# A change to a kernel

A Trainium2 kernel in Tile. Each change is traced through the code before it is run; then its result is given, and at the end why.

## The reference

~~~python
import numpy as np
def setup_inputs():
    batch, seq, hidden, n_heads = (16, 512, 768, 12)
    head_dim = hidden // n_heads
    return {'x': np.random.randn(batch, seq, hidden).astype(np.float32), 'weight': np.random.randn(hidden, hidden).astype(np.float32), 'cos': np.random.randn(seq, head_dim).astype(np.float32), 'sin': np.random.randn(seq, head_dim).astype(np.float32), 'n_heads': n_heads}
def reference(x: np.ndarray, weight: np.ndarray, cos: np.ndarray, sin: np.ndarray, n_heads: int) -> np.ndarray:
    batch, seq, hidden = x.shape
    head_dim = hidden // n_heads
    y = np.matmul(x, weight)
    y = y.reshape(batch, seq, n_heads, head_dim)
    y1, y2 = (y[..., :head_dim // 2].copy(), y[..., head_dim // 2:].copy())
    cos_exp = cos[np.newaxis, :, np.newaxis, :].copy()
    sin_exp = sin[np.newaxis, :, np.newaxis, :].copy()
    cos1, cos2 = (cos_exp[..., :head_dim // 2].copy(), cos_exp[..., head_dim // 2:].copy())
    sin1, sin2 = (sin_exp[..., :head_dim // 2].copy(), sin_exp[..., head_dim // 2:].copy())
    out1 = y1 * cos1 - y2 * sin1
    out2 = y2 * cos2 + y1 * sin2
    out = np.concatenate([out1, out2], axis=-1)
    return out.reshape(batch, seq, hidden).astype(np.float32)
import numpy as _np_drawn
_drawn = setup_inputs
def setup_inputs():
    _np_drawn.random.seed(54217700)
    return _drawn()
~~~

## The kernel

This version passes the check below.

~~~python
from contextlib import ExitStack
import numpy as np
import concourse.bass as bass
import concourse.tile as tile
from concourse import mybir
from concourse.bass import ds, ts
from concourse._compat import with_exitstack
FP32 = mybir.dt.float32
FP16 = mybir.dt.float16
MULT = mybir.AluOpType.mult
ADD = mybir.AluOpType.add
@with_exitstack
def kernel_body(
    ctx: ExitStack,
    tc: tile.TileContext,
    x: bass.AP,
    weight: bass.AP,
    cos: bass.AP,
    sin: bass.AP,
    n_heads: int,
    out: bass.AP,
):
    nc = tc.nc
    P = nc.NUM_PARTITIONS
    B, S, H = x.shape
    NH = int(n_heads)
    D = H // NH
    HD = D // 2
    NKT = H // P
    NMB = B * S // P
    SB = S // P
    NSPLIT = [(0, 512), (512, H - 512)]
    HALVES = [(0, H // 2), (H // 2, H // 2)]
    FIRST = 3
    AHEAD = 8
    xf = x.rearrange("b s h -> (b s) h")
    of = out.rearrange("b s h -> (b s) h")
    konst = ctx.enter_context(tc.tile_pool(name="konst", bufs=1))
    ident = konst.tile([P, P], FP16)
    cos_sb = konst.tile([P, SB, D], FP32)
    tee_sb = konst.tile([P, SB, D], FP32)
    w_raw = konst.tile([P, NKT, H], FP32)
    w_sb = konst.tile([P, NKT, H], FP16)
    xpool = ctx.enter_context(tc.tile_pool(name="xpool", bufs=AHEAD + 3))
    cpool = ctx.enter_context(tc.tile_pool(name="cpool", bufs=4))
    tpool = ctx.enter_context(tc.tile_pool(name="tpool", bufs=FIRST + 2))
    rpool = ctx.enter_context(tc.tile_pool(name="rpool", bufs=4))
    opool = ctx.enter_context(tc.tile_pool(name="opool", bufs=5))
    pt_pool = ctx.enter_context(tc.tile_pool(name="pt", bufs=2, space=bass.MemoryType.PSUM))
    py_pool = ctx.enter_context(tc.tile_pool(name="py", bufs=3, space=bass.MemoryType.PSUM))
    xss, x16, xTT, psys, ovs = {}, {}, {}, {}, {}
    def copy(eng, o, i_):
        if eng is nc.scalar:
            eng.copy(out=o, in_=i_)
        else:
            eng.tensor_copy(out=o, in_=i_)
    def load(i):
        xss[i] = xpool.tile([P, H], FP32, tag="xs", name="xs")
        nc.sync.dma_start(out=xss[i], in_=xf[ts(i, P), :])
    wv = weight.rearrange("(kt p) n -> p kt n", p=P)
    def load_w(kt):
        nc.sync.dma_start(out=w_raw[:, kt], in_=wv[:, kt])
    def cast_w(kt):
        nc.vector.tensor_copy(out=w_sb[:, kt], in_=w_raw[:, kt])
    def cast(i, eng):
        x16[i] = cpool.tile([P, H], FP16, tag="xc", name="xc")
        copy(eng, x16[i], xss.pop(i))
    def transpose(i, eng):
        xc = x16.pop(i)
        pt = pt_pool.tile([P, NKT, P], FP16, tag="pt", name="pt")
        for kt in range(NKT):
            nc.tensor.transpose(pt[:, kt, :], xc[:, ts(kt, P)], ident)
        xTT[i] = tpool.tile([P, NKT, P], FP16, tag="xT", name="xT")
        copy(eng, xTT[i], pt)
    def mm(i, kt, parts=NSPLIT):
        if i not in psys:
            psys[i] = py_pool.tile([P, 2, 512], FP32, tag="psy", name="psy").rearrange(
                "p b n -> p (b n)"
            )
        for noff, nsz in parts:
            nc.tensor.matmul(
                psys[i][:, ds(noff, nsz)],
                xTT[i][:, kt, :],
                w_sb[:, kt, ds(noff % H, nsz)],
                start=(kt == 0),
                stop=(kt == NKT - 1),
            )
    def rope(i, c0, n, ps, add_eng):
        sb = i % SB
        nh = n // D
        tv = rpool.tile([P, H], FP32, tag="tv", name="tv")[:, :n]
        qv = rpool.tile([P, H], FP32, tag="qv", name="qv")[:, :n]
        nc.vector.tensor_tensor(
            out=tv.rearrange("p (h d) -> p h d", d=D),
            in0=ps.rearrange("p (h d) -> p h d", d=D),
            in1=cos_sb[:, sb, :].unsqueeze(1).broadcast_to((P, nh, D)),
            op=MULT,
        )
        nc.vector.tensor_tensor(
            out=qv.rearrange("p (h t d) -> p h t d", t=2, d=HD),
            in0=ps.rearrange("p (h t d) -> p h t d", t=2, d=HD)[:, :, ::-1, :],
            in1=tee_sb[:, sb, :].rearrange("p (t d) -> p t d", t=2)
            .unsqueeze(1).broadcast_to((P, nh, 2, HD)),
            op=MULT,
        )
        ov = ovs[i]
        add_eng.tensor_tensor(out=ov[:, ds(c0, n)], in0=tv, in1=qv, op=ADD)
    def rope_whole(i):
        ovs[i] = opool.tile([P, H], FP32, tag="ov", name="ov")
        rope(i, 0, H, psys.pop(i)[:, 0:H], nc.gpsimd)
    def store(i):
        nc.scalar.dma_start(out=of[ts(i, P), :], in_=ovs.pop(i))
    id_dram = nc.inline_tensor(np.eye(P, dtype=np.float16), name="identity")
    nc.scalar.dma_start(out=ident, in_=id_dram.ap())
    load(0)
    load_w(0)
    load_w(1)
    load(1)
    load_w(2)
    nc.scalar.dma_start(out=cos_sb, in_=cos.rearrange("(sb p) d -> p sb d", p=P))
    nc.scalar.dma_start(out=tee_sb, in_=sin.rearrange("(sb p) d -> p sb d", p=P))
    load_w(3)
    load(2)
    load_w(4)
    load_w(5)
    for i in range(FIRST, AHEAD):
        load(i)
    cast(0, nc.vector)
    transpose(0, nc.vector)
    for kt in (0, 1):
        cast_w(kt)
        mm(0, kt)
    cast(1, nc.scalar)
    transpose(1, nc.scalar)
    mm(1, 0)
    mm(1, 1)
    for kt in (2, 3):
        cast_w(kt)
        mm(0, kt)
        mm(1, kt)
    cast(2, nc.scalar)
    transpose(2, nc.scalar)
    nc.vector.tensor_scalar_mul(
        out=tee_sb[:, :, 0:HD], in0=tee_sb[:, :, 0:HD], scalar1=-1.0
    )
    for kt in range(4):
        mm(2, kt)
    for kt in (4, 5):
        cast_w(kt)
        if kt == 5:
            cast(3, nc.scalar)
            transpose(3, nc.scalar)
        for i in range(FIRST):
            mm(i, kt)
            if kt == 5:
                rope_whole(i)
                xTT.pop(i)
    cast(4, nc.scalar)
    for i in range(FIRST, NMB):
        if i + AHEAD - FIRST < NMB:
            load(i + AHEAD - FIRST)
        if i + 2 < NMB:
            cast(i + 2, nc.scalar) if i + 2 > 4 else None
        if i + 1 < NMB:
            transpose(i + 1, nc.scalar)
        if i < NMB - 1:
            for kt in range(NKT):
                mm(i, kt)
            rope_whole(i)
            store(i - 3)
    i = NMB - 1
    ovs[i] = opool.tile([P, H], FP32, tag="ov", name="ov")
    for n, (c0, sz) in enumerate(HALVES):
        for kt in range(NKT):
            if i not in psys:
                psys[i] = py_pool.tile([P, 2, 512], FP32, tag="psy", name="psy")
            nc.tensor.matmul(
                psys[i][:, n, 0:sz],
                xTT[i][:, kt, :],
                w_sb[:, kt, ds(c0, sz)],
                start=(kt == 0),
                stop=(kt == NKT - 1),
            )
    for j in range(NMB - 4, NMB - 1):
        store(j)
    for n, (c0, sz) in enumerate(HALVES):
        rope(i, c0, sz, psys[i][:, n, 0:sz], nc.vector)
        nc.sync.dma_start(out=of[ts(i, P), ds(c0, sz)], in_=ovs[i][:, ds(c0, sz)])
_INS = ['x', 'weight', 'cos', 'sin', 'n_heads']
_OUTS = [((16, 512, 768), 'float32')]
_NUMBERS = {'n_heads': 12}
def kernel(**inputs):
    import numpy as _np
    import concourse.bacc as _bacc
    import concourse.tile as _tile
    from concourse import mybir as _mybir
    from concourse.bass_utils import run_bass_kernel_spmd as _run
    nc = _bacc.Bacc("TRN2", target_bir_lowering=False, num_devices=1)
    arrays, args = {}, []
    for name in _INS:
        if name in _NUMBERS:
            args.append(_NUMBERS[name])
            continue
        a = _np.ascontiguousarray(inputs[name])
        if a.dtype.kind in "iu":
            a = a.astype(_np.int64)
        arrays[f"in_{name}_dram"] = a
        args.append(nc.dram_tensor(f"in_{name}_dram", a.shape, _mybir.dt.from_np(a.dtype), kind="ExternalInput").ap())
    for i, (shape, dtype) in enumerate(_OUTS):
        dt = _mybir.dt.from_np(_np.dtype(dtype))
        args.append(nc.dram_tensor(f"out_{i}_dram", shape, dt, kind="ExternalOutput").ap())
    with _tile.TileContext(nc) as tc:
        kernel_body(tc, *args)
    r = _run(nc, [arrays], core_ids=[0])
    got = tuple(r.results[0][f"out_{i}_dram"] for i in range(len(_OUTS)))
    return got[0]
~~~

## The check

Each version is built for the chip and then run in the instruction-level simulator with its race detector on. The run must end, and the outputs must be finite and agree with the reference within bounds. A version can fail by a data race, a semaphore race, a deadlock, NaN or inf, wrong values, a read of memory that it has not written, or a refusal by the build. The simulator fills memory that was never written with NaN and refuses most reads of bytes that still belong to an earlier tile. Tile gives a tile its slot at its first write; tiles of one tag take their slots in the order in which the code first writes them, while other ready work may be reordered; a deadlock over slots is found when the kernel is built. The race detector takes semaphore waits and drains, with what follows from them, as order. Queue order serves between TensorE's matmuls and transposes, except in the row-tile case below; on another engine it does not order a compute instruction's write after an earlier compute instruction's read, whatever the distance. It also counts as data races, when nothing orders them, two engines on one PSUM bank and 32-partition quadrant, reads included; two matmuls from different row tiles of one tiling mode into one bank and quadrant; and two Pool instructions in which different Q7 cores both read or both write the same 16 partitions, the cores being counted from each operand's start partition. A wait on an engine's compute instruction covers its earlier compute instructions. Most reads of SBUF or PSUM bytes last written under another tensor's name are refused, padding included.

## Change 1, to the kernel above

~~~diff
--- before.py
+++ after.py
@@ -26,65 +26,73 @@
     NH = int(n_heads)
     D = H // NH
     HD = D // 2
-    NKT = H // P
+    R = 32
+    NQ = P // R
+    KQ = H // NQ
+    NT = KQ // (2 * R)
     NMB = B * S // P
     SB = S // P
     NSPLIT = [(0, 512), (512, H - 512)]
     HALVES = [(0, H // 2), (H // 2, H // 2)]
-    FIRST = 3
-    AHEAD = 8
-    xf = x.rearrange("b s h -> (b s) h")
     of = out.rearrange("b s h -> (b s) h")
     konst = ctx.enter_context(tc.tile_pool(name="konst", bufs=1))
-    ident = konst.tile([P, P], FP16)
     cos_sb = konst.tile([P, SB, D], FP32)
     tee_sb = konst.tile([P, SB, D], FP32)
-    w_raw = konst.tile([P, NKT, H], FP32)
-    w_sb = konst.tile([P, NKT, H], FP16)
-    xpool = ctx.enter_context(tc.tile_pool(name="xpool", bufs=AHEAD + 3))
-    cpool = ctx.enter_context(tc.tile_pool(name="cpool", bufs=4))
-    tpool = ctx.enter_context(tc.tile_pool(name="tpool", bufs=FIRST + 2))
+    w_raw = konst.tile([P, NT, 2, H], FP32)
+    w_sb = konst.tile([P, NT, 2, H], FP16)
+    xpool = ctx.enter_context(tc.tile_pool(name="xpool", bufs=3))
+    cpool = ctx.enter_context(tc.tile_pool(name="cpool", bufs=2))
+    tpool = ctx.enter_context(tc.tile_pool(name="tpool", bufs=2))
     rpool = ctx.enter_context(tc.tile_pool(name="rpool", bufs=4))
     opool = ctx.enter_context(tc.tile_pool(name="opool", bufs=5))
-    pt_pool = ctx.enter_context(tc.tile_pool(name="pt", bufs=2, space=bass.MemoryType.PSUM))
-    py_pool = ctx.enter_context(tc.tile_pool(name="py", bufs=3, space=bass.MemoryType.PSUM))
+    py_pool = ctx.enter_context(tc.tile_pool(name="py", bufs=4, space=bass.MemoryType.PSUM))
+    NJ = S // R
     xss, x16, xTT, psys, ovs = {}, {}, {}, {}, {}
-    def copy(eng, o, i_):
-        if eng is nc.scalar:
-            eng.copy(out=o, in_=i_)
+    def load(b, j0=0, nj=NJ):
+        if b not in xss:
+            xss[b] = xpool.tile([P, NJ, KQ], FP32, tag="xs", name="xs")
+        for q in range(NQ):
+            nc.sync.dma_start(
+                out=xss[b][ts(q, R), j0 : j0 + nj, :],
+                in_=x[b, ds(j0 * R, nj * R), ts(q, KQ)].rearrange("(j r) k -> r j k", r=R),
+            )
+    def load_w(t):
+        for q in range(NQ):
+            nc.scalar.dma_start(
+                out=w_raw[ts(q, R), t],
+                in_=weight[ds(q * KQ + t * 2 * R, 2 * R), :].rearrange(
+                    "(r e) n -> r e n", e=2
+                ),
+            )
+    def prepare(b, j0=0, nj=NJ, eng=None):
+        if b not in x16:
+            x16[b] = cpool.tile([P, NJ, KQ], FP16, tag="xc", name="xc")
+            xTT[b] = tpool.tile([P, NT, NJ, 2 * R], FP16, tag="xT", name="xT")
+        src, mid = xss[b][:, j0 : j0 + nj], x16[b][:, j0 : j0 + nj]
+        if eng is nc.vector:
+            nc.vector.tensor_copy(out=mid, in_=src)
         else:
-            eng.tensor_copy(out=o, in_=i_)
-    def load(i):
-        xss[i] = xpool.tile([P, H], FP32, tag="xs", name="xs")
-        nc.sync.dma_start(out=xss[i], in_=xf[ts(i, P), :])
-    wv = weight.rearrange("(kt p) n -> p kt n", p=P)
-    def load_w(kt):
-        nc.sync.dma_start(out=w_raw[:, kt], in_=wv[:, kt])
-    def cast_w(kt):
-        nc.vector.tensor_copy(out=w_sb[:, kt], in_=w_raw[:, kt])
-    def cast(i, eng):
-        x16[i] = cpool.tile([P, H], FP16, tag="xc", name="xc")
-        copy(eng, x16[i], xss.pop(i))
-    def transpose(i, eng):
-        xc = x16.pop(i)
-        pt = pt_pool.tile([P, NKT, P], FP16, tag="pt", name="pt")
-        for kt in range(NKT):
-            nc.tensor.transpose(pt[:, kt, :], xc[:, ts(kt, P)], ident)
-        xTT[i] = tpool.tile([P, NKT, P], FP16, tag="xT", name="xT")
-        copy(eng, xTT[i], pt)
-    def mm(i, kt, parts=NSPLIT):
+            nc.scalar.copy(out=mid, in_=src)
+        nc.vector.transpose(
+            out=xTT[b][:, :, j0 : j0 + nj].bitcast(FP32).rearrange("p t j r -> p j t r"),
+            in_=mid.bitcast(FP32).rearrange("p j (t r) -> p j t r", t=NT),
+        )
+    def mm(i, t, parts=NSPLIT):
+        b, g = divmod(i, SB)
         if i not in psys:
             psys[i] = py_pool.tile([P, 2, 512], FP32, tag="psy", name="psy").rearrange(
                 "p b n -> p (b n)"
             )
-        for noff, nsz in parts:
-            nc.tensor.matmul(
-                psys[i][:, ds(noff, nsz)],
-                xTT[i][:, kt, :],
-                w_sb[:, kt, ds(noff % H, nsz)],
-                start=(kt == 0),
-                stop=(kt == NKT - 1),
-            )
+        xT = xTT[b].rearrange("p t j (r e) -> p t j r e", e=2)
+        for e in range(2):
+            for noff, nsz in parts:
+                nc.tensor.matmul(
+                    psys[i][:, ds(noff, nsz)],
+                    xT[:, t, ts(g, NQ), :, e],
+                    w_sb[:, t, e, ds(noff, nsz)],
+                    start=(t == 0 and e == 0),
+                    stop=(t == NT - 1 and e == 1),
+                )
     def rope(i, c0, n, ps, add_eng):
         sb = i % SB
         nh = n // D
@@ -110,81 +118,57 @@
         rope(i, 0, H, psys.pop(i)[:, 0:H], nc.gpsimd)
     def store(i):
         nc.scalar.dma_start(out=of[ts(i, P), :], in_=ovs.pop(i))
-    id_dram = nc.inline_tensor(np.eye(P, dtype=np.float16), name="identity")
-    nc.scalar.dma_start(out=ident, in_=id_dram.ap())
-    load(0)
-    load_w(0)
-    load_w(1)
-    load(1)
-    load_w(2)
+    for g in range(SB):
+        load(0, g * NQ, NQ)
+        if g < NT:
+            load_w(g)
     nc.scalar.dma_start(out=cos_sb, in_=cos.rearrange("(sb p) d -> p sb d", p=P))
     nc.scalar.dma_start(out=tee_sb, in_=sin.rearrange("(sb p) d -> p sb d", p=P))
-    load_w(3)
+    load(1)
     load(2)
-    load_w(4)
-    load_w(5)
-    for i in range(FIRST, AHEAD):
-        load(i)
-    cast(0, nc.vector)
-    transpose(0, nc.vector)
-    for kt in (0, 1):
-        cast_w(kt)
-        mm(0, kt)
-    cast(1, nc.scalar)
-    transpose(1, nc.scalar)
-    mm(1, 0)
-    mm(1, 1)
-    for kt in (2, 3):
-        cast_w(kt)
-        mm(0, kt)
-        mm(1, kt)
-    cast(2, nc.scalar)
-    transpose(2, nc.scalar)
+    for g in range(NT):
+        prepare(0, g * NQ, NQ, nc.scalar)
+        for e in range(2):
+            nc.vector.tensor_copy(out=w_sb[:, g, e], in_=w_raw[:, g, e])
+        for t in range(g):
+            mm(g, t)
+        for i in range(g + 1):
+            mm(i, g)
     nc.vector.tensor_scalar_mul(
         out=tee_sb[:, :, 0:HD], in0=tee_sb[:, :, 0:HD], scalar1=-1.0
     )
-    for kt in range(4):
-        mm(2, kt)
-    for kt in (4, 5):
-        cast_w(kt)
-        if kt == 5:
-            cast(3, nc.scalar)
-            transpose(3, nc.scalar)
-        for i in range(FIRST):
-            mm(i, kt)
-            if kt == 5:
-                rope_whole(i)
-                xTT.pop(i)
-    cast(4, nc.scalar)
-    for i in range(FIRST, NMB):
-        if i + AHEAD - FIRST < NMB:
-            load(i + AHEAD - FIRST)
-        if i + 2 < NMB:
-            cast(i + 2, nc.scalar) if i + 2 > 4 else None
-        if i + 1 < NMB:
-            transpose(i + 1, nc.scalar)
-        if i < NMB - 1:
-            for kt in range(NKT):
-                mm(i, kt)
-            rope_whole(i)
-            store(i - 3)
+    prepare(0, NT * NQ, NQ, nc.scalar)
+    for i in range(NT):
+        rope_whole(i)
+    for i in range(NT, NMB - 1):
+        b, g = divmod(i, SB)
+        if g == 0 and b + 2 < B:
+            load(b + 2)
+        if b + 1 < B:
+            prepare(b + 1, g * NQ, NQ)
+        for t in range(NT):
+            mm(i, t)
+        rope_whole(i)
+        store(i - 3)
     i = NMB - 1
     ovs[i] = opool.tile([P, H], FP32, tag="ov", name="ov")
+    ps = py_pool.tile([P, 2, 512], FP32, tag="psy", name="psy")
+    b, g = divmod(i, SB)
+    xT = xTT[b].rearrange("p t j (r e) -> p t j r e", e=2)
     for n, (c0, sz) in enumerate(HALVES):
-        for kt in range(NKT):
-            if i not in psys:
-                psys[i] = py_pool.tile([P, 2, 512], FP32, tag="psy", name="psy")
-            nc.tensor.matmul(
-                psys[i][:, n, 0:sz],
-                xTT[i][:, kt, :],
-                w_sb[:, kt, ds(c0, sz)],
-                start=(kt == 0),
-                stop=(kt == NKT - 1),
-            )
+        for t in range(NT):
+            for e in range(2):
+                nc.tensor.matmul(
+                    ps[:, n, 0:sz],
+                    xT[:, t, ts(g, NQ), :, e],
+                    w_sb[:, t, e, ds(c0, sz)],
+                    start=(t == 0 and e == 0),
+                    stop=(t == NT - 1 and e == 1),
+                )
     for j in range(NMB - 4, NMB - 1):
         store(j)
     for n, (c0, sz) in enumerate(HALVES):
-        rope(i, c0, sz, psys[i][:, n, 0:sz], nc.vector)
+        rope(i, c0, sz, ps[:, n, 0:sz], nc.vector)
         nc.sync.dma_start(out=of[ts(i, P), ds(c0, sz)], in_=ovs[i][:, ds(c0, sz)])
 _INS = ['x', 'weight', 'cos', 'sin', 'n_heads']
 _OUTS = [((16, 512, 768), 'float32')]
~~~

### Trace

1. The hunks, with P=128, R=32, NQ=4, KQ=192, NT=3, NJ=16, SB=4, NMB=64.
- Constants and pools: `ident`, `pt_pool` and the TensorE transposes go. `w_raw`/`w_sb` become [128,3,2,768]. `xs` has 3 slots, `xc` 2, `xT` 2, `psy` 4.
- `load`: one `xs` tile [128,16,192] per batch, four DMAs by quadrant.
- `load_w`: now on the scalar queue, four DMAs into `w_raw[ts(q,R), t]`.
- `prepare`: cast into `xc`, then `nc.vector.transpose` on fp32 views into `xT` [128,3,16,64].
- `mm`: two `e` passes, with a strided 3-D stationary operand.
- Prologue, main loop and tail are rewritten for batches. `rope` and `store` are unchanged.

2. Space. PSUM: `psy` is 2 banks, times 4 slots gives 8 banks, exactly all of them, and no other PSUM pool remains. SBUF per partition in bytes:
- `cos_sb` and `tee_sb`: 2048
- `w_raw`: 18432
- `w_sb`: 9216
- `xs`: 3×12288
- `xc`: 2×6144
- `xT`: 2×6144
- `tv` and `qv`: 8×3072
- `ov`: 5×3072

The total is about 131 KB, far below 208 KiB.

3. Layout of x. `load` puts `x[b, j*32+r, q*192+k]` at `xs[q*32+r, j, k]`. The partition comes from dim 0 of the SBUF side, and runs are 768 contiguous bytes. After the cast and `bitcast(FP32)`, a row has 96 words, split `(t r)` as 3×32. Word (t,c) holds k = t*64+2c and t*64+2c+1.

4. The transpose. The Trainium skill, "VectorE: DVE Perf Modes", states that the DVE transposes independent 32×32 blocks, SBUF to SBUF. Input and output are both walked as `p j t r`, 32 words innermost, shape [128,4,3,32]. Each (quadrant, j, t) block swaps r and c. So `xT[q*32+c, t, j, 2r+e]` = `x[b, j*32+r, q*192+t*64+2c+e]`. The output view has strides j=32, t=512, r=1 words, three free dims, all inside the partition.

5. Does the weight follow the same permutation? `load_w` reads rows `q*KQ + t*2*R + (2r+e)` into partition q*32+r, slot (t,e). That is row q*192+t*64+2c+e for partition q*32+c, the k of step 4. The six (t,e) matmuls over 128 partitions cover all 768 rows once. The stationary columns `ts(g,NQ), :` give m = (j−4g)*32+r, which is sequence row g*128+m. With i = 4b+g this matches `sb = i % SB` and `of[ts(i,P)]`.

6. Do packed fp16 pairs survive as fp32? The word's exponent is the odd element's 5 exponent bits plus its top 3 mantissa bits. All ones would need an fp16 inf or NaN, which randn data does not give. A zero exponent needs an odd element below about 2^-17, roughly 6e-6 of 3.1M odd elements, so about 20 words are fp32 subnormals. Whether the transpose flushes them, the Trainium skill does not say. An fp32-to-fp32 move has no cast, so the printed lines give no loss. A flush would zero about 20 x values and show as wrong values.

7. Is the stationary operand legal? `xT[:, t, ts(g,NQ), :, e]` has dims [step 64, 4] and [step 2, 32], which together form one step-2 walk of 128 columns. For e=1 it starts 2 bytes past a word boundary. The Trainium skill, "SBUF — State Buffer", asks only element-size alignment. The Trainium skill, "TensorE: Matmul & The Clock Gate", allows a column step from −1,023 to 1,024 on the fast weight path. K=128, M=128 and N of 512, 256 or 384 each fit one bank, and both inputs are fp16.

8. Prologue accumulation order.
- g=0: `mm(0,0)`.
- g=1: `mm(1,0)`, `mm(0,1)`, `mm(1,1)`.
- g=2: `mm(2,0)`, `mm(2,1)`, `mm(0,2)`, `mm(1,2)`, `mm(2,2)`.

Each block gets t=0,1,2 once, in order, and `w_sb[:, t]` is cast in trip g=t before use. `start` falls on the first matmul of each bank, since the two parts lie in different banks. Three `psy` tiles are live of four, and different live tiles never share a bank. The tail uses bank n per half.

9. Is every `xT` slice written before it is read? Batch 0: j 0–11 in the prologue, and j 12–15 by `prepare(0, NT*NQ, NQ)` before `mm(3, ·)`. In the main loop at i=4b+g, `prepare(b+1, 4g, 4)` runs. For b≥1, g takes 0..3, so batches 2..15 are fully prepared: i=4..7 fills batch 2, and i=56..59 fills batch 15.

10. Batch 1 is prepared only while b=0. The loop is `range(NT, NMB - 1)`, so it starts at i=3, which is b=0, g=3. The only call is `prepare(1, 12, 4)`. The prologue calls `prepare` with batch 0 alone. So `xTT[1]` is allocated, but only j=12..15 are written. At i=4 (b=1, g=0), `mm(4,0)` reads `xT[:, 0, 0:4, :, 0]` of `xTT[1]`, and no line writes those bytes. The same holds for i=5 and i=6. `xTT[1]` is the second tile of a two-slot tag, so its slot is fresh. This is a read of never-written SBUF on every schedule. The build traces it, because the key exists and the tile has a first write.

11. Loads. `load(1)` and `load(2)` come in the prologue. i=4 loads batch 3 and i=52 loads batch 15, and at i=56 `b+2<B` is false. Every batch is loaded once.

12. Can slots deadlock?
- `xs[3]` needs the slot of `xs[0]`, whose last reader is the prologue cast. `xs[4]` at i=8 needs `xs[1]`, read last at i=3.
- `xc[2]` at i=4 needs `xc[0]`, freed by the last prologue transpose.
- `xT[2]` at i=4 needs `xT[0]`, read last by `mm(3,2)`. That matmul waits on nothing later.
- Middle trip i=32: `xT[9]` waits for `mm(31,2)`, which precedes it.
- `ov`: tiles 0..3 are live at i=3 and `store(0)` follows, so at most four unstored of five. Stores cover 0..59 in the loop, 60..62 in the tail, and block 63 by halves.

No cycle appears, so the build does not stop on slots.

13. Neighbours and removed waits. The in-place negation of `tee_sb` precedes the first `rope` and is a tracked dependency on one tile. The removed `pt` copies' waits on `pt` were only for tiles that are gone. GpSimd's add has all operands starting at partition 0. Only VectorE reads `psy`, after the matmuls, so no second engine meets a bank unordered.

14. Weighing. The layout, the accumulation flags and the slots close. A refusal of the 4-D fp32 transpose or of the strided stationary operand is possible, but no printed line or stated rule shows one. The subnormal question of step 6 is only possible and would appear at the final comparison. The gap of step 10 is certain and is met early in the run. NaN in output blocks 4..6 would be its downstream form if the read itself were let through. The forecast is that the kernel builds and then fails at `mm(4,0)` on a read of unwritten `xTT[1]`.

Verdict before the run: it reads memory that it has not written, or goes out of bounds (chance of passing: 2 in 100).

### Result

The version read memory that it had not written, or went out of bounds.

~~~text
RuntimeError: Attempt to read data for sbuf tensor xT_196 (id: 25) accessed memory that's uninitialized
~~~

## Trying a fix

Step 10 found this fault. The message's `xT_196` is likely `xTT[1]`, whose j=0..11 the matmuls of blocks 4 to 6 read unwritten. Three `prepare(1, ...)` calls beside the prologue's `rope_whole` calls supply them before i=4; id 25 is only the tensor's number.

~~~diff
--- before.py
+++ after.py
@@ -140,4 +140,5 @@
     prepare(0, NT * NQ, NQ, nc.scalar)
     for i in range(NT):
+        prepare(1, i * NQ, NQ)
         rope_whole(i)
     for i in range(NT, NMB - 1):
~~~

With j=0, 4 and 8 prepared in the prologue and j=12 at i=3, `xTT[1]` is whole before `mm(4, 0)`. `load(1)` already precedes them, and the second `xc` and `xT` slots are free, so no space or slot order changes. The remaining risk is a hidden fault in the values: the packed fp32 transpose with subnormal words, or the strided stationary operand. The layout arithmetic makes passing likely. Chance of passing: 87 in 100.

The patched version passed the check.

The run confirms that the three added calls fill j=0..11 of `xTT[1]` and that the outputs agree with the reference in the simulator, the patched version not having been run on a chip. It does not show which instruction made the refused read. The patch cures the fault and gives up no part of the change. The same three calls could also stand at the head of the trip i=3, before `mm(4, 0)`.

## Why change 1 failed

The rule that decides is the check's: a matmul's read of memory that the version has not written is a failure. Before the change, each block had its own `xT` tile, written whole before its matmuls: by the prologue for blocks 0 to 3, and by `transpose(i + 1, nc.scalar)` one trip ahead from block 4 on.

A chip would be harmed (not run): the code leaves blocks 4 to 6, 384 output rows, computed from whatever those SBUF bytes held.

The trace in hindsight. Step 10 decided it.

The first result settles part of step 14's doubt: the build accepted the 4-D fp32 transpose and the strided stationary operand, since the run reached a read. The patched version keeps both and passes the comparison. That bears out, in the simulator, the block order that step 4 inferred and the weight permutation of step 5. For step 6 it shows only that whatever became of the subnormal words stayed within the bounds. Step 6 counts one `x` value per flushed word, but each word holds two, so a flush would zero about 40 values, half of them already below about 2^-17. The trace named no second certain fault, and none showed.

To carry over. When a look-ahead producer is keyed on the loop's own index, as `prepare(b + 1, ...)` is, and a prologue peels off the first trips, list which slices those skipped trips would have written. Check that some line still writes them before the first read.
